# A change to a kernel

A Trainium2 kernel in raw Bass for eight cores. Each change is traced through the code before it is run; then its result is given, and at the end why.

## The inputs

From the reference program:

~~~python
D_MODEL = 1024
BATCH = 8
SEQ = 2048
DEPTH = 1
HEAD_DIM = 64
DIL_CONFIGS = ((128, 1), (512, 4), (2048, 16))
DIL_HEADS = 8
DIL_WIDTH = DIL_HEADS * HEAD_DIM
DIL_BLOCK = 64
NA_HEADS = 8
NA_WIDTH = NA_HEADS * HEAD_DIM
NA_ROWS_MAX = 8
NA_COLS = 16
GRID_W = 64
MEM_LEN = 256
MEM_HEADS = 4
MEM_HEAD_DIM = 128
MEM_WIDTH = MEM_HEADS * MEM_HEAD_DIM
ROPE_THETA = 500000.0
ROPE_DIM = HEAD_DIM // 4
N_BRANCH = 3
BRANCH_WIDTH = 512
EPS = 1e-6
NEG = -1e30
kernel_name = 'hybrid_dilated_neighbourhood_memory_block'
def setup_inputs(seed: int = 0) -> dict:
    key = jax.random.key(seed)
    ks = jax.random.split(key, 14)
    f32 = jnp.float32
    n_in = int(sum(_in_sizes()))
    def nrm(k, shape, scale):
        return jax.random.normal(k, shape, f32) * scale
    return {
        'x': nrm(ks[0], (BATCH, SEQ, D_MODEL), 1.0),
        'mem': nrm(ks[1], (BATCH, MEM_LEN, D_MODEL), 1.0),
        'pre_norm': 1.0 + nrm(ks[2], (DEPTH, D_MODEL), 0.05),
        'w_in': nrm(ks[3], (DEPTH, D_MODEL, n_in), D_MODEL ** -0.5),
        'merge_bias': nrm(ks[4], (DEPTH, N_BRANCH, D_MODEL), 0.1),
        'na_rpb': nrm(ks[5], (DEPTH, NA_HEADS, 2 * NA_ROWS_MAX - 1, 2 * NA_COLS - 1), 0.1),
        'mem_norm': 1.0 + nrm(ks[6], (DEPTH, D_MODEL), 0.05),
        'w_mem_kv': nrm(ks[7], (DEPTH, D_MODEL, 2 * MEM_WIDTH), D_MODEL ** -0.5),
        'w_branch_a': nrm(ks[8], (DEPTH, BRANCH_WIDTH, D_MODEL), BRANCH_WIDTH ** -0.5),
        'w_branch_b': nrm(ks[9], (DEPTH, BRANCH_WIDTH, D_MODEL), BRANCH_WIDTH ** -0.5),
        'w_branch_c': nrm(ks[10], (DEPTH, BRANCH_WIDTH, D_MODEL), BRANCH_WIDTH ** -0.5),
        'w_out': nrm(ks[11], (DEPTH, D_MODEL, D_MODEL), D_MODEL ** -0.5),
        'post_norm': 1.0 + nrm(ks[12], (DEPTH, D_MODEL), 0.05),
    }
~~~

## The kernel

This version passes the check below. Parts that the changes do not touch are left out, as marked.

~~~python
import numpy as np
import ml_dtypes
import concourse.bass as bass
import concourse.mybir as mybir
from concourse.bass_utils import run_bass_kernel_spmd
F32 = mybir.dt.float32
BF16 = mybir.dt.bfloat16
AF = mybir.ActivationFunctionType
ALU = mybir.AluOpType
S = 2048
D = 1024
NIN = 11264
DILS = (1, 4, 16)
OFF_B = 4608
OFF_CQ = 6144
AORD = ((0, 2, 1), (0, 2, 1))
OFF_GA = 6656
OFF_GB = 7168
OFF_GC = 7680
OFF_ML = 8192
EPS = 1e-6
NEG = -9984.0
NW = 8
NX = 8
NXO = 6
NON = 3
NPB = 4
NFIN = 3
NE = 23
NP = 12
SB, NB, DB = 2, 0, 1
DENSE = (4, 5, 6, 7)
MPAIR = ((4, 5), (6, 7), (2, 3), (0, 1))
def na_blocks():
    def seg(b, t, u0, u1, x):
        d0 = 2 * t - (8 * b + u0)
        return (t, u0, u1 - u0 + 1, (6 - d0) if x else (17 - d0))
# ... lines 38 to 61 left out
def band_steps(g):
    dil = DILS[g]
    L = S // dil
# ... lines 65 to 92 left out
    def __init__(self, engine):
        self.engine = engine
        self.passed = {}
    def wait_ge(self, sem, value):
        if value > self.passed.get(id(sem), 0):
            self.engine.wait_ge(sem, value)
            self.passed[id(sem)] = value
class Plan:
    def __init__(self):
        self.jobs = []
# ... lines 103 to 123 left out
        self.nd_free = (0, 0)
    def count(self, what, by=1):
        self.n[what] = self.n.get(what, 0) + by
        return self.n[what]
    def now(self, what):
        return self.n.get(what, 0)
    def add(self, kind, **at):
        at["kind"] = kind
        self.jobs.append(at)
        return at
    def turn(self, what, n):
        v = self.ring.get(what, 0)
        self.ring[what] = v + 1
        return v % n
    def later(self, slots, f):
        self.waiting.append([slots, f])
    def tick(self):
        due = [w for w in self.waiting if w[0] <= 1]
        self.waiting = [[s - 1, f] for s, f in self.waiting if s > 1]
        for _, f in due:
            f()
    def bank(self, hold=False):
        while True:
            b = DENSE[self.bank_ring % len(DENSE)]
            self.bank_ring += 1
            if b not in self.held:
                break
        if hold:
            self.held.add(b)
        return b
    def allow(self, limit, after=None):
        self.limit = limit
        self.issue(after)
    def issue(self, after=None):
        while self.issued < min(len(self.specs), self.limit) and self.free:
            j = self.issued
            s = self.slot[j] = self.free.pop(0)
            self.uses[s] += 1
            self.loaded[j] = 16 * self.uses[s]
            self.add("wload", spec=j, slot=s, freed=self.freed[s], after=after)
            self.issued += 1
    def weights(self, name):
        j = self.idx[name]
        assert j < self.issued, (name, j, self.issued)
        return dict(spec=j, slot=self.slot[j], loaded=self.loaded[j])
    def release(self, name, what="dg"):
        s = self.slot[self.idx[name]]
        self.free.append(s)
        self.freed[s] = (what, self.now(what))
        self.issue()
def build():
    nc = bass.Bass("TRN2", target_bir_lowering=False)
    def din(name, shape, dt=F32):
        return nc.dram_tensor(name, list(shape), dt, kind="ExternalInput").ap()
# ... lines 178 to 187 left out
    rpbg = din("rpbg", [128, 8, NE * 64])
# ... lines 189 to 191 left out
    out = nc.dram_tensor("out", [S, D], F32, kind="ExternalOutput").ap()
    scr_a = nc.dram_tensor("scr_a", [2, S], F32).ap()
    scr_f = nc.dram_tensor("scr_f", [NFIN, 1024], F32).ap()
    def sb(name, shape, dt):
        return nc.sbuf_tensor(name, list(shape), dt).__enter__()
# ... lines 197 to 217 left out
    psall = nc.psum_tensor("psall", [128, 8 * 512], F32).__enter__()
    arena = sb("arena", [128, 75264 // 2], BF16)
    def at(off, size, dt):
        v = arena[:, off // 2:(off + size) // 2]
        return v if dt is BF16 else v.bitcast(dt)
    def bank(i):
        return psall[:, i * 512:(i + 1) * 512]
# ... lines 225 to 253 left out
    def sem(name):
        return nc.semaphore(name).__enter__()
# ... lines 256 to 258 left out
    s_w = [sem("w_loaded%d" % i) for i in range(NW)]
    s_wb = sem("wb_loaded")
    s_rp = [sem("rp_loaded%d" % i) for i in range(2)]
# ... lines 262 to 267 left out
    S_ = {k: sem(k) for k in ("dg", "aev", "dev", "pa", "sc", "exp", "mask", "pv", "ae", "de", "arec", "frec", "rm",
# ... lines 269 to 277 left out
    P = Plan()
    def spec(name, ap, nch):
        P.idx[name] = len(P.specs)
        P.specs.append((ap, nch))
    def spec_in(name, c0):
        spec(name, w_in[:, c0:c0 + 256], 8)
# ... lines 284 to 314 left out
    P.allow(1)
    def group_start(kind, wname, hold=False, **a_):
        b = P.bank(hold)
        fa, fd = P.emptied[b]
        return dict(g=kind, w=P.weights(wname), bank=b, fa=fa, fd=fd, **a_)
    def group_done(j, aev=False, dev=False):
        j["dg"] = P.count("dg")
        P.held.discard(j["bank"])
        j["aev"] = P.count("aev") if aev else 0
        j["dev"] = P.count("dev") if dev else 0
        P.emptied[j["bank"]] = (j["aev"], j["dev"])
    subs = [(hf, g, jj) for hf in range(2) for g in AORD[hf] for jj in range(2)]
    def v_half(wname, slot, kp, u, tok, tiles, last, st):
        def f():
            if u == 0:
                st["j"] = group_start("v", wname, True, slot=slot, kp=kp, tok=[])
            j = st["j"]
            j["tok"].append(tok)
            P.add("mm", j=j, u=u, tiles=tiles)
            if u == 1:
                group_done(j, aev=True)
                j["vfree"] = P.v_free.get((slot, kp), 0)
                P.v_ready[slot, kp] = j["aev"]
                P.add("ev", j=j)
                if last:
                    P.release(wname)
        return f
    def v_halves(pi, kp):
        hf, g = pi // 3, AORD[pi // 3][pi % 3]
        dil = DILS[g]
        nbt = S // dil // 128
        st = {}
        l = []
        for u in range(2):
            r, mb = (2 * kp + u) // nbt, (2 * kp + u) % nbt
            t0 = dil * 128 * mb + r
            l.append(v_half("A%d%dv" % (hf, g), pi % 2, kp, u, (t0, dil), (t0 // 128, 1) if dil == 1 else (0, 16),
                            kp == 7, st))
        return l
    def v_group(pi, kp):
        l = v_halves(pi, kp)
        return lambda: (l[0](), l[1]())
    def vB_group(hf, kp):
        st = {}
        l = [v_half("B%dv" % hf, hf, kp, u, (128 * (2 * kp + u), 1), (0, 16), kp == 7, st) for u in range(2)]
        return lambda: (l[0](), l[1]())
    def qk_group(w, which, tb):
        if w < 12:
            hf, g, jj = subs[w]
            wname, dil = "A%d%d%s" % (hf, g, "qk"[which]), DILS[g]
        else:
            wname, dil, jj = "B%d%s" % ((w - 12) // 2, "qk"[which]), 1, (w - 12) % 2
        def f():
            j = group_start("qk", wname, jj=jj, which=which, tb=tb, slot=w % 3, dil=dil, free=P.qk_free.get(w % 3, 0))
            P.add("mm", j=j, u=0, tiles=(4 * tb, 4))
            group_done(j, aev=True)
            P.qk_ready[w, which, tb] = j["aev"]
            P.add("ev", j=j)
            if jj == 1 and tb == 3:
                P.release(wname)
        return f
    rot_of = [None, None]
    def rope_gather(w, which):
        i = P.turn("rot", 2)
        k = P.count("rot")
        r = dict(w=w, which=which, slot=w % 3, i=i, k=k, use=(k + 1) // 2, aev=P.qk_ready[w, which, 3],
                 g=subs[w][1], back=rot_of[i])
        r["back_n"] = 32 * P.count("back%d%d" % (r["slot"], which))
        rot_of[i] = r
        P.qk_ready[w, which] = r
        P.add("gather", j=r)
        return r
    def rope_chain(w, which, d1=2, d2=3):
        def f():
            r = rope_gather(w, which)
            P.later(d1, lambda: P.add("rot", j=r))
            P.later(d2, lambda: P.add("scatter", j=r))
        return f
    def both(a_, b_):
        return lambda: (a_(), b_())
    def qk_groups(w, which):
        l = [qk_group(w, which, tb) for tb in range(4)]
        if w < 12:
            l[3] = both(l[3], rope_chain(w, which))
        return l
    def km_chunk(hp):
        def f():
            j = group_start("km", "KM%d" % hp, hp=hp)
            P.add("mm", j=j, u=0, tiles=None)
            group_done(j, aev=True)
            P.n["km%d" % hp] = j["aev"]
            P.n["mem_dg"] = j["dg"]
            P.add("ev", j=j)
            P.release("KM%d" % hp)
        return f
    def vm_chunk(mt):
        def f():
            j = group_start("vm", "VM0", mt=mt, w2=P.weights("VM1"))
            P.add("mm", j=j, u=0, tiles=None)
            group_done(j, aev=True)
            P.n["vm"] = j["aev"]
            P.n["mem_dg"] = j["dg"]
            P.add("ev", j=j)
            if mt == 1:
                P.release("VM0")
                P.release("VM1")
        return f
    def gate_chunk(kind, jp, tb):
        wname = "G%s%d" % (kind, jp // 2)
        def f():
            j = group_start("gate" + kind, wname, jp=jp, tb=tb)
            P.add("mm", j=j, u=0, tiles=(4 * tb, 4))
            group_done(j, aev=True, dev=True)
            j["i"] = P.turn("gt", 2)
            j["free"] = P.gt_free[j["i"]]
            P.n["z%s%d_%d" % (kind, jp, tb)] = j["dev"]
            if kind == "A":
                j["pa"] = P.n["z_pa%d" % tb] = P.count("pa")
                j["za"] = P.now("za%d" % jp)
                P.gt_free[j["i"]] = (j["dev"], j["pa"])
            else:
                j["acc_pa"] = P.now("za%d" % (2 + jp // 2))
                P.gt_free[j["i"]] = (j["dev"], 0)
            P.add("ev", j=j)
            if jp % 2 == 1 and tb == 3:
                P.release(wname)
        return f
    qc_ready = {}
    qc_free = {}
    def cq_chunk(h, tb):
        wname = "CQ%d" % (h // 2)
        i = (4 * h + tb) % 4
        def f():
            j = group_start("cq", wname, h=h, tb=tb, i=i)
            P.add("mm", j=j, u=0, tiles=(4 * tb, 4))
            group_done(j, aev=True)
            j["qcfree"] = qc_free.get(i, 0)
            j["mem_dg"] = P.now("mem_dg")
            qc_ready[i] = j["aev"]
            P.add("ev", j=j)
            if h % 2 == 1 and tb == 3:
                P.release(wname)
        return f
    def bias_piece(pair, n):
        k = P.count("eb")
        i = (k - 1) % 2
        P.add("bias", pair=pair, w0=NP * (n // 2), w1=(NP, NE)[n // 2], h=n % 2, k=k, i=i, use=(k + 1) // 2, mask=P.now("mask_of%d" % (pair - 2)))
    def a_final(hf, jj):
        k = P.count("afin")
        r = dict(hf=hf, jj=jj, k=k, de=P.now("de"), sq=18)
        P.add("aden", j=r)
        P.later(1, lambda: P.add("arec", j=r))
        def prods():
            r["pa"] = P.count("pa", 4)
            P.n["za%d" % (2 * hf + jj)] = r["pa"]
            P.add("aprod", j=r)
        P.later(2, lambda: P.add("aback", j=r))
        P.later(4, prods)
    pend_pv = []
    def drain_pv(keep):
        while len(pend_pv) > keep:
            pend_pv.pop(0)()
    def step(**a_):
        j = dict(n=P.count("sc"), ip=P.turn("p", NPB), **a_)
        j["pfree"] = P.p_free[j["ip"]]
        return j
    def att_items(w):
        hf, g, jj = subs[w]
        vslot = (w // 2) % 2
        first_g = AORD[hf][0] == g
        last_g = AORD[hf][2] == g
        dil = DILS[g]
        steps, blocks, mi = band_steps(g)
        segs_of = {}
        for si, st in enumerate(steps):
            for ti, t in enumerate(st):
                for sg in t[4]:
                    segs_of.setdefault(sg[0], []).append((si, ti))
        pv_steps = [[] for _ in range(len(steps) + 1)]
        for bi, lst in segs_of.items():
            for (si, ti) in lst:
                tgt = si
                if bi > 0 and si == max(v_[0] for v_ in segs_of[bi - 1]) and dil == 1:
                    tgt = si + 1
                pv_steps[tgt].append((bi, si, ti))
        ptile = {}
        def s_part(si):
            st = steps[si]
            j = step(slot=w % 3, w=w, mms=[t[:4] for t in st], back=[P.qk_ready[w, which]["back_n"] for which in range(2)],
                     lo=st[0][3], hi=st[-1][3] + st[-1][2], mi=mi)
            P.qk_free[w % 3] = j["n"]
            ptile[si] = j
            P.add("score", j=j)
            def mask():
                j["mask"] = P.count("mask")
                P.add("mask", j=j)
            return mask
        def evict(bi, b0, bw, pv, last):
            r = dict(bi=bi, b0=b0, bw=bw, dil=dil, jj=jj, first=first_g, pv=pv, acc_pa=P.now("za%d" % jj) if hf else 0)
            if first_g:
                r["ae"] = P.count("ae", 2)
            else:
                r["ae"] = P.now("ae")
                r["de_before"] = P.now("de")
                r["de"] = P.count("de", 2)
            P.nd_free = (P.now("ae"), P.now("de"))
            P.add("acc", j=r)
            if last and last_g:
                P.later(1, lambda: a_final(hf, jj))
        def pv_part(si):
            work = sorted(pv_steps[si])
            for bi in sorted({v_[0] for v_ in work}):
                its = [(a, b) for (v_, a, b) in work if v_ == bi]
                allsegs = segs_of[bi]
                mms = []
                need_v = need_m = 0
                n = P.count("pv")
                for (s_, t_) in its:
                    kt, q0, nq, scol, segs = steps[s_][t_]
                    (_, bc, off, m_) = [v_ for v_ in segs if v_[0] == bi][0]
                    sj = ptile[s_]
                    mms.append((sj["ip"], kt, bc, scol + off, m_, (s_, t_) == allsegs[0], (s_, t_) == allsegs[-1]))
                    need_v = max(need_v, P.v_ready[vslot, kt // 2])
                    need_m = max(need_m, sj["mask"])
                    P.v_free[vslot, kt // 2] = n
                    P.p_free[sj["ip"]] = n
                P.add("pv", mms=mms, jj=jj, vslot=vslot, need_v=need_v, need_m=need_m, nd=P.nd_free, pv=n)
                if its[-1] == allsegs[-1]:
                    evict(bi, *blocks[bi], n, bi == len(blocks) - 1)
        n_pv = len(steps) + (1 if pv_steps[-1] else 0)
        return s_part, pv_part, len(steps), n_pv
    def run_window(w, dense):
        s_part, pv_part, nslots, n_pv = att_items(w)
        done = 0
        for n in range(nslots):
            drain_pv(1)
            mask = s_part(n)
            pend_pv.append(lambda n=n: pv_part(n))
            goal = (n + 1) * len(dense) // nslots
            half = done + max(1, (goal - done) // 2) if goal > done else done
            while done < half:
                dense[done]()
                done += 1
            mask()
            P.tick()
            while done < goal:
                dense[done]()
                done += 1
        if n_pv > nslots:
            pend_pv.append(lambda: pv_part(nslots))
    vh = [v_halves(0, kp) for kp in range(8)]
    todo = [(t + 2, vh[t // 2][t % 2]) for t in range(16)]
    for tb in range(4):
        for n, (w, which) in enumerate(((0, 0), (0, 1), (1, 0), (1, 1))):
            todo.append((4 * tb + 5 + n, qk_group(w, which, tb)))
    todo.sort(key=lambda e_: e_[0])
    for tt in range(NX):
        P.add("xload", tt=tt)
    did = 0
    AFTER = {2: 2, 4: 3, 9: 4, 12: 5, 14: 6}
    for it in range(20):
        if it < 18:
            P.add("xnorm", tt=it)
            if it + NX < 18:
                P.add("xload", tt=it + NX)
        if it in AFTER:
            P.allow(AFTER[it], after=it)
        if it == 15:
            P.allow(len(P.specs), after=15)
        if 1 <= it <= 18:
            P.add("xtrans", tt=it - 1)
        while did < len(todo) and todo[did][0] <= it:
            todo[did][1]()
            did += 1
    while did < len(todo):
        todo[did][1]()
        did += 1
    chains = []
    for w in range(2):
        rq = rope_gather(w, 0)
        chains.append(rq)
        rk = rope_gather(w, 1)
        if w == 0:
            for kp in range(6):
                v_group(1, kp)()
        for kind in ("rot", "scatter"):
            for r in (rq, rk):
                P.add(kind, j=r)
    for w in range(12):
        vl = []
        if w < 2:
            vl = [v_group(1, 6 + w)]
        elif w < 10:
            vl = [v_group(w // 2 + 1, 4 * (w % 2) + kp) for kp in range(4)]
        else:
            vl = [vB_group(0, 4 * (w % 2) + kp) for kp in range(4)]
            vl += [km_chunk(0), vm_chunk(0), vm_chunk(1)] if w == 10 else [km_chunk(1)]
        dense = qk_groups(w + 2, 0) + vl + qk_groups(w + 2, 1)
        if w == 11:
            for n in range(4):
                dense.insert(3 * n + 3, lambda n=n: bias_piece(0, n))
        run_window(w, dense)
    sc_c = float(128 ** -0.5)
    fin_free = [0] * NFIN
    fin_n = {}
    def fin(zkind, zj, tb, pv):
        i = P.turn("fin", NFIN)
        r = dict(zkind=zkind, zj=zj, tb=tb, i=i, free=fin_free[i], pv=pv, ae=P.count("ae"), de=P.count("de"),
                 z=P.n["z%s%d_%d" % (zkind, zj, tb)], frec=P.count("frec"))
        nd_ = 32 if zkind == "B" else 16
        r["back_before"] = fin_n.get(("back", i), 0)
        r["scr_n"] = fin_n[("scr", i)] = fin_n.get(("scr", i), 0) + 16
        for k in ("den", "back"):
            r[k + "_n"] = fin_n[(k, i)] = fin_n.get((k, i), 0) + nd_
        P.nd_free = (r["ae"], r["de"])
        assert r["free"] is not None
        fin_free[i] = None
        P.add("fin", j=r)
        def prod():
            fin_free[i] = P.n["z_pa%d" % tb] = P.count("pa")
            P.add("fprod", j=r)
        P.later(1, lambda: P.add("fden", j=r))
        P.later(2, lambda: (P.add("frec", j=r), P.add("fscr", j=r)))
        P.later(3, lambda: P.add("fback", j=r))
        P.later(4, prod)
    def b_items(pair, b):
        hf, jj, w = pair // 2, pair % 2, 12 + pair
        steps = nablocks[b]
        items = []
        for si, st in enumerate(steps):
            def item(si=si, st=st):
                need = max([P.qk_ready[w, 0, b]] + [P.qk_ready[w, 1, t // 4] for (t, _, _, _, _) in st])
                j = step(slot=w % 3, st=st, b=b, pair=pair, need=need, ncol=st[-1][4] + 64 * st[-1][2])
                P.qk_free[w % 3] = j["n"]
                P.add("scoreB", j=j)
                def mask():
                    j["mask"] = P.n["mask_of%d" % pair] = P.count("mask")
                    P.add("maskB", j=j)
                def pv():
                    n = P.count("pv")
                    tiles = {t // 2 for (t, _, _, _, _) in st}
                    P.add("pvB", j=j, si=si, last=si == len(steps) - 1, hf=hf, jj=jj, nd=P.nd_free, pv=n,
                          need_v=max(P.v_ready[hf, t] for t in tiles))
                    P.p_free[j["ip"]] = n
                    if si == len(steps) - 1:
                        fin("B", pair, b, n)
                return mask, pv
            items.append(item)
        return items
    def c_item(h, tb):
        def item():
            i = (4 * h + tb) % 4
            j = step(h=h, i=i, need=max(qc_ready[i], P.now("km%d" % (h // 2))))
            qc_free[i] = j["n"]
            P.add("scoreC", j=j)
            def pv():
                n = P.count("pv")
                P.add("pvC", j=j, h=h, nd=P.nd_free, pv=n, need_v=P.now("vm"))
                P.p_free[j["ip"]] = n
                fin("C", h, tb, n)
            return None, pv
        return item
    nablocks = na_blocks()
    for pair in range(4):
        w = 12 + pair
        qkl, vl, gal = [], [], []
        if pair < 2:
            qkl = qk_groups(w + 2, 0) + qk_groups(w + 2, 1)
            vl = [vB_group(1, 4 * pair + kp) for kp in range(4)]
        else:
            gal = [gate_chunk("A", 2 * (pair - 2) + n // 4, n % 4) for n in range(8)]
        for b in range(4):
            items = b_items(pair, b) + [c_item(pair, b)]
            dense = [cq_chunk(pair, b), gate_chunk("B", pair, b), gate_chunk("C", pair, b)]
            dense += qkl[2 * b:2 * b + 2] + vl[b:b + 1] + gal[2 * b:2 * b + 2]
            if pair < 3:
                dense.insert(2, lambda: bias_piece(pair + 1, b))
            done = 0
            for n, item in enumerate(items):
                drain_pv(1)
                mask, pv = item()
                pend_pv.append(pv)
                if mask is not None:
                    mask()
# ... lines 699 to 705 left out
    for nh in range(2):
        for nc4 in range(4):
            for tb in range(4):
                n = 0
                for b in range(3):
# ... lines 711 to 718 left out
                    if nh == 0 and nc4 == 0 and tb == 3 and b == 0:
                        assert not P.waiting
                    P.add("merge", nh=nh, nc4=nc4, tb=tb, b=b, n=n, ml=P.weights("ML%d%d%d" % (nh, b, nc4 // 2)),
                          wb=P.weights("WB%d" % b) if nh == 0 else None, z=P.now("z_pa%d" % tb))
# ... lines 723 to 731 left out
    def tensor_program(nc_):
        pe = Once(nc_.tensor)
        e = nc_.tensor
        def weights(w):
            pe.wait_ge(s_w[w["slot"]], w["loaded"])
            src, nch = P.specs[w["spec"]]
            return ring[w["slot"]][:, 0:nch * src.shape[1]].rearrange("p (c n) -> p c n", c=nch)
        def tokens_ready(t0, n):
            pe.wait_ge(s_hta, (t0 + n - 1) // 2 + 1)
            if t0 + n >= 2:
                pe.wait_ge(s_htd, (t0 + n) // 2)
        for a in P.jobs:
# ... lines 744 to 795 left out
            elif kind == "score":
# ... lines 797 to 800 left out
                for which in range(2):
                    pe.wait_ge(s_back[j["slot"]][which], j["back"][which])
                qT, kT = qk[j["slot"]]
                for (kt, q0, nq, scol) in j["mms"]:
# ... lines 805 to 834 left out
            elif kind == "pvB":
                j, jj = a["j"], a["jj"]
                pe.wait_ge(s_aev, a["need_v"])
                pe.wait_ge(s_mask, j["mask"])
                pe.wait_ge(s_ae, a["nd"][0])
                pe.wait_ge(s_de, a["nd"][1])
# ... lines 841 to 900 left out
        for tt in range(16):
# ... lines 902 to 914 left out
    def o_bank(tt):
        b0 = MPAIR[tt % 4][0]
        return psall[:, b0 * 512:(b0 + 2) * 512]
    def scalar_program(nc_):
# ... lines 919 to 922 left out
        for a in P.jobs:
            kind = a["kind"]
            if kind == "xnorm":
                tt, i, i3 = a["tt"], a["tt"] % NX, a["tt"] % 4
                ss, rs = stat[:, i3, 0:1], stat[:, i3, 1:2]
                act.wait_ge(s_x[i], 16 * (tt // NX + 1))
                if tt == 3:
                    act.wait_ge(s_set, 3)
                e.activation(out=sqs[i3], in_=xss[i], func=AF.Square, accum_out=ss).then_inc(s_sq, 1)
                act.wait_ge(s_sq, tt + 1)
                if tt >= 4:
                    act.wait_ge(s_rstd, tt - 3)
                e.activation(out=rs, in_=ss, func=AF.Sqrt, bias=epsT[:, 0:1], scale=1.0 / D).then_inc(s_rs, 1)
            elif kind == "xtrans" and a["tt"] % 2 == 0:
                tt = a["tt"]
                dst = hT[:, :, tt * 128:(tt + 1) * 128] if tt < 16 else memT[:, :, (tt - 16) * 128:(tt - 15) * 128]
                act.wait_ge(s_tr, tt + 1)
                e.activation(out=dst, in_=bank(SB).bitcast(BF16).rearrange("p (c t) -> p c t", c=8),
                             func=AF.Copy).then_inc(s_hta, 1)
            elif kind == "ev":
                j, g = a["j"], a["j"]["g"]
                act.wait_ge(s_dg, j["dg"])
                o = bank(j["bank"])
                if g == "v":
                    act.wait_ge(s_pv, j["vfree"])
                    e.activation(out=vAs[j["slot"]][:, 2 * j["kp"]:2 * j["kp"] + 2, :],
                                 in_=o.rearrange("p (u n) -> p u n", u=2), func=AF.Copy).then_inc(s_aev, 1)
                elif g == "qk":
                    act.wait_ge(s_sc, j["free"])
                    if j["slot"] == 2:
                        act.wait_ge(s_norm, 18)
                    dst, dil, tb = qk[j["slot"]][j["which"]], j["dil"], j["tb"]
                    if dil == 1:
                        dst = dst[:, tb * 512:(tb + 1) * 512]
                    else:
                        nm = 512 // dil
                        dst = dst.rearrange("p (r m) -> p m r", r=dil)[:, tb * nm:(tb + 1) * nm, :]
                        o = o.rearrange("p (m r) -> p m r", r=dil)
                    e.activation(out=dst, in_=o, func=AF.Copy).then_inc(s_aev, 1)
                elif g == "km":
                    e.activation(out=kmT[:, 2 * j["hp"]:2 * j["hp"] + 2, :], in_=o.rearrange("p (u n) -> p u n", u=2),
                                 func=AF.Copy).then_inc(s_aev, 1)
                elif g == "vm":
                    e.activation(out=vm[:, j["mt"], :], in_=o, func=AF.Copy).then_inc(s_aev, 1)
                elif g in ("gateA", "gateB", "gateC"):
                    act.wait_ge(s_dev, j["free"][0])
                    act.wait_ge(s_pa, j["free"][1])
                    act.wait_ge(s_rot, 24)
                    e.activation(out=gts[j["i"]], in_=o, func=AF.Tanh, scale=0.5).then_inc(s_aev, 1)
                elif g == "cq":
                    act.wait_ge(s_dg, j["mem_dg"])
                    act.wait_ge(s_sc, j["qcfree"])
                    e.activation(out=qcs[j["i"]], in_=o, func=AF.Copy).then_inc(s_aev, 1)
            elif kind in ("score", "scoreB", "scoreC"):
                j = a["j"]
                act.wait_ge(s_tr, 18)
                act.wait_ge(s_sc, j["n"])
                act.wait_ge(s_pv, j["pfree"])
                sv = psall[:, SB * 512:(SB + 2) * 512].rearrange("p (h x) -> p h x", h=2)
                lo, hi = (j["lo"], j["hi"]) if kind == "score" else (0, j["ncol"]) if kind == "scoreB" else (0, 512)
                e.activation(out=ps[j["ip"]][:, :, lo:hi], in_=sv[:, :, lo:hi], func=AF.Exp,
                             scale=sc_c if kind == "scoreC" else 0.125).then_inc(s_exp, 1)
            elif kind == "acc" and a["j"]["first"]:
                r = a["j"]
                act.wait_ge(s_norm, 18)
                act.wait_ge(s_pv, r["pv"])
                act.wait_ge(s_pa, r["acc_pa"])
                for acc, bk in ((accn, NB), (accd, DB)):
                    av, bv = block_views(acc, bk, r)
                    e.activation(out=av, in_=bv, func=AF.Copy).then_inc(s_ae, 1)
            elif kind == "bias":
                act.wait_ge(s_rp[a["i"]], 16 * a["use"])
                act.wait_ge(s_rot, 24)
                act.wait_ge(s_mask, a["mask"])
                e.activation(out=ebr[a["pair"] % 2][:, a["h"], a["w0"]:a["w1"], :],
                             in_=rps[a["i"]].rearrange("p (w q) -> p w q", q=64)[:, 0:a["w1"] - a["w0"], :],
                             func=AF.Exp).then_inc(s_eb, 1)
            elif kind == "fin":
# ... lines 1001 to 1005 left out
            elif kind == "merge":
# ... lines 1007 to 1011 left out
                e.activation(out=sgs[(n - 1) % 4], in_=bank(MPAIR[(n - 1) % 4][0]), func=AF.Sigmoid,
                             bias=mb_sb[:, b * 8 + nch:b * 8 + nch + 1]).then_inc(s_sig, 1)
        act.wait_ge(s_tt, 96)
        for tt in range(16):
# ... lines 1016 to 1022 left out
            if tt >= 2:
                act.wait_ge(s_ord, tt - 1)
            e.activation(out=stat2[:, 2 + i:3 + i], in_=stat2[:, i:i + 1], func=AF.Sqrt, bias=epsT[:, 0:1],
                         scale=1.0 / D).then_inc(s_ors, 1)
    def block_views(acc, bk, r):
        bi, b0, bw, dil, jj = r["bi"], r["b0"], r["bw"], r["dil"], r["jj"]
        if dil == 1:
            return acc[:, jj, b0:b0 + bw], bank(bk)[:, 0:bw]
        if dil == 4:
            return acc[:, jj, bi::4], bank(bk)
        return (acc[:, jj, :].rearrange("p (m r) -> p r m", r=16)[:, 4 * bi:4 * bi + 4, :],
                bank(bk).rearrange("p (r m) -> p r m", r=4))
    def vector_program(nc_):
# ... lines 1036 to 1038 left out
        e.memset(epsT[:, :], EPS).then_inc(s_set, 1)
        for a in P.jobs:
            kind = a["kind"]
            if kind == "xnorm":
# ... lines 1043 to 1071 left out
            elif kind == "rot":
                r = a["j"]
                ti = {0: 0, 1: 1, 2: 2}[r["g"]]
                dve.wait_ge(s_gat[r["i"]], 96 * r["use"])
                dve.wait_ge(c_sem["rope0" if ti == 0 else "rope1"], 16)
                dve.wait_ge(s_rot, r["k"] - 1)
# ... lines 1078 to 1081 left out
            elif kind == "mask":
                j = a["j"]
                dve.wait_ge(s_exp, j["n"])
                dve.wait_ge(c_sem["mask"], 16)
                n_ = j["hi"] - j["lo"]
                pv_ = ps[j["ip"]][:, :, j["lo"]:j["hi"]]
# ... lines 1088 to 1101 left out
            elif kind == "maskB":
                j = a["j"]
                pair = j["pair"]
                dve.wait_ge(s_exp, j["n"])
                dve.wait_ge(s_eb, 4 * pair + 4)
                for (t, u0, n, s0, off) in j["st"]:
                    pv_ = ps[j["ip"]][:, :, off:off + 64 * n].rearrange("p h (w q) -> p h w q", q=64)
# ... lines 1109 to 1148 left out
        for tt in range(16):
            scale_and_add(tt)
    def pool_program(nc_):
        pool = Once(nc_.gpsimd)
        e = nc_.gpsimd
        for a in P.jobs:
            kind = a["kind"]
            if kind == "wload":
                src, nch = P.specs[a["spec"]]
                s = a["slot"]
                if a["after"] is not None:
                    pool.wait_ge(s_x[a["after"] % NX], 16 * (a["after"] // NX + 1))
                pool.wait_ge(S_[a["freed"][0]], a["freed"][1])
                e.dma_start(out=ring[s][:, 0:nch * src.shape[1]].rearrange("p (c n) -> p c n", c=nch),
                            in_=src.rearrange("(c p) n -> p c n", p=128)).then_inc(s_w[s], 16)
            elif kind == "aprod":
                r = a["j"]
# ... lines 1166 to 1168 left out
                for tb in range(4):
                    sl = slice(tb * 512, (tb + 1) * 512)
                    e.tensor_tensor(out=za[:, 2 * r["hf"] + r["jj"], sl], in0=accn[:, r["jj"], sl], in1=accd[:, r["jj"], sl],
                                    op=ALU.mult).then_inc(s_pa, 1)
            elif kind == "ev" and a["j"]["g"] == "gateA":
                j = a["j"]
                z = za[:, j["jp"], j["tb"] * 512:(j["tb"] + 1) * 512]
# ... lines 1176 to 1184 left out
            elif kind == "wbload":
                pool.wait_ge(s_mask, end["mask"])
                pool.wait_ge(s_pa, end["pa"])
                pool.wait_ge(s_dev, end["dev"])
# ... lines 1189 to 1193 left out
                pool.wait_ge(s_tt, 3 * n - 1)
                if n > 1:
                    pool.wait_ge(s_y, n - 1)
                ta, tb_, tc = (tts[(3 * n - 3 + b) % 4] for b in range(3))
                e.tensor_tensor(out=uu, in0=ta, in1=tb_, op=ALU.add).then_inc(s_uu, 1)
                pool.wait_ge(s_uu, n)
                pool.wait_ge(s_tt, 3 * n)
                pool.wait_ge(s_sc, end["sc"])
                pool.wait_ge(s_pv, end["pv"])
                e.tensor_tensor(out=yT[:, a["nch"], sl], in0=uu, in1=tc, op=ALU.add).then_inc(s_y, 1)
    def sync_program(nc_):
        sp = Once(nc_.sync)
        e = nc_.sync
        for a in P.jobs:
            kind = a["kind"]
            if kind == "xload":
                tt, i = a["tt"], a["tt"] % NX
                if tt >= NX:
                    sp.wait_ge(s_norm, tt - NX + 1)
                src = x[tt * 128:(tt + 1) * 128, :] if tt < 16 else mem[(tt - 16) * 128:(tt - 15) * 128, :]
                e.dma_start(out=xss[i], in_=src).then_inc(s_x[i], 16)
                if tt == 0:
                    e.dma_start(out=ident[:, :], in_=c_ident[:, :]).then_inc(c_sem["ident"], 16)
                    e.dma_start(out=gbc, in_=g_pre[:, :]).then_inc(c_sem["gpre"], 16)
                if tt == 15:
                    e.dma_start(out=gbm, in_=g_mem[:, :]).then_inc(c_sem["gmem"], 16)
                if tt == 17:
                    e.dma_start(out=at(40960, 4096, F32).rearrange("p (k n) -> p k n", k=2),
                                in_=c_rope[:, 0:2, :]).then_inc(c_sem["rope0"], 16)
                    e.dma_start(out=maskA[:, :, :], in_=c_mask[:, :, :]).then_inc(c_sem["mask"], 16)
            elif kind == "gather":
                r = a["j"]
                src, i = qk[r["slot"]][r["which"]], r["i"]
                R, Rs = rots[i]
                sp.wait_ge(s_aev, r["aev"])
                if r["back"] is not None:
                    p_ = r["back"]
                    sp.wait_ge(s_rot, p_["k"])
                    sp.wait_ge(s_back[p_["slot"]][p_["which"]], p_["back_n"])
                for h in range(2):
                    o = 64 * h
                    e.dma_start(out=R[o:o + 64, :], in_=src[o:o + 16, :]).then_inc(s_gat[i], 16)
                    e.dma_start(out=Rs[o:o + 32, :], in_=src[o + 8:o + 16, :]).then_inc(s_gat[i], 16)
                    e.dma_start(out=Rs[o + 32:o + 64, :], in_=src[o:o + 8, :]).then_inc(s_gat[i], 16)
            elif kind == "scatter":
                r = a["j"]
                dst = qk[r["slot"]][r["which"]]
                sp.wait_ge(s_rot, r["k"])
                for h in range(2):
                    o = 64 * h
                    e.dma_start(out=dst[o:o + 16, :], in_=rots[r["i"]][0][o:o + 64, :]).then_inc(
                        s_back[r["slot"]][r["which"]], 16)
                if r["k"] == 4:
                    e.dma_start(out=at(45056, 8192, F32).rearrange("p (k n) -> p k n", k=4),
                                in_=c_rope[:, 2:6, :]).then_inc(c_sem["rope1"], 16)
                    e.dma_start(out=mb_sb[:, :], in_=mbias[:, :]).then_inc(c_sem["mb"], 16)
            elif kind == "aden":
                r = a["j"]
                sp.wait_ge(s_de, r["de"])
                sp.wait_ge(s_ascr, 16 * (r["k"] - 1))
                for h in range(2):
                    e.dma_start(out=cA[64 * h:64 * h + 64, :], in_=accd[64 * h:64 * h + 1, r["jj"], :]).then_inc(s_aden, 16)
            elif kind == "aback":
                r = a["j"]
                sp.wait_ge(s_arec, r["k"])
                sp.wait_ge(s_aback, 32 * (r["k"] - 1))
                e.dma_start(out=scr_a[:, :].rearrange("h (p c) -> (h p) c", p=64), in_=cA[:, :]).then_inc(s_ascr, 16)
                sp.wait_ge(s_ascr, 16 * r["k"])
                for h in range(2):
                    e.dma_start(out=accd[64 * h:64 * h + 64, r["jj"], :], in_=scr_a[h:h + 1, :].broadcast_to((64, S))
                                ).then_inc(s_aback, 16)
            elif kind == "bias":
                i = a["i"]
                sp.wait_ge(s_rot, 24)
                if a["k"] > 2:
                    sp.wait_ge(s_eb, a["k"] - 2)
                e.dma_start(out=rps[i][:, 0:64 * (a["w1"] - a["w0"])],
                            in_=rpbg[:, 2 * a["pair"] + a["h"], 64 * a["w0"]:64 * a["w1"]]).then_inc(s_rp[i], 16)
            elif kind == "fden":
                r = a["j"]
                i = r["i"]
                sp.wait_ge(s_ae, r["ae"])
                if r["zkind"] == "B":
                    for h in range(2):
                        e.dma_start(out=cB[i][64 * h:64 * h + 64, :], in_=dS[i][64 * h:64 * h + 1, :]).then_inc(s_fden[i], 16)
                else:
                    e.dma_start(out=cB[i][:, 0:4], in_=dS[i][0:1, :]).then_inc(s_fden[i], 16)
            elif kind == "fscr":
                r = a["j"]
                i = r["i"]
                n_ = 8 if r["zkind"] == "B" else 4
                sp.wait_ge(s_frec, r["frec"])
                sp.wait_ge(s_fback[i], r["back_before"])
                e.dma_start(out=scr_f[i:i + 1, 0:128 * n_].rearrange("o (p c) -> (o p) c", p=128),
                            in_=cB[i][:, 0:n_]).then_inc(s_fscr[i], 16)
            elif kind == "fback":
                r = a["j"]
                i = r["i"]
                sp.wait_ge(s_fscr[i], r["scr_n"])
                if r["zkind"] == "B":
                    for h in range(2):
                        e.dma_start(out=dS[i][64 * h:64 * h + 64, :],
                                    in_=scr_f[i:i + 1, 512 * h:512 * h + 512].broadcast_to((64, 512))).then_inc(s_fback[i], 16)
                else:
                    e.dma_start(out=dS[i], in_=scr_f[i:i + 1, 0:512].broadcast_to((128, 512))).then_inc(s_fback[i], 16)
            elif kind == "oload":
                sp.wait_ge(s_pa, end["pa"])
                sp.wait_ge(s_dev, end["dev"])
                sp.wait_ge(s_pv, end["pv"])
                e.dma_start(out=gpost, in_=g_post[:, :]).then_inc(c_sem["gpost"], 16)
                for tt in range(3):
                    xo_load(sp, e, tt)
        sp.wait_ge(s_mg, 96)
        for tt in range(3, NXO):
            xo_load(sp, e, tt)
        for tt in range(16):
            sp.wait_ge(s_fin, tt + 1)
            e.dma_start(out=out[tt * 128:(tt + 1) * 128, :], in_=ons[tt % NON]).then_inc(s_out[tt % NON], 16)
            if tt + NXO < 16:
                xo_load(sp, e, tt + NXO)
        for i in range(NON):
            sp.wait_ge(s_out[i], 16 * len(range(i, 16, NON)))
    def xo_load(sp, e, tt):
        e.dma_start(out=xos[tt % NXO], in_=x[tt * 128:(tt + 1) * 128, :]).then_inc(s_fx[tt % NXO], 16)
    tensor_program(nc)
# ... lines 1319 to 1323 left out
def host_consts():
# ... lines 1325 to 1331 left out
    d, t = (p % 64) // 4, p % 4
    for g, dil in enumerate(DILS):
        place = 512 * t[:, None] + np.arange(512)[None, :]
        length = S // dil
        pos = (dil * (place % length) + place // length).astype(np.float32)
        ang = pos * inv[d % 8][:, None]
        rope[:, 2 * g] = np.cos(ang)
        rope[:, 2 * g + 1] = np.sin(ang) * np.where(d < 8, -1.0, 1.0)[:, None]
    c["c_rope"] = rope
    k = np.arange(128)[:, None]
    q = np.arange(256)[None, :]
    band = ((q - 128 <= k) & (k <= q)).astype(np.float32)
    mask = np.stack([np.concatenate([band, band], axis=1), np.tile(band[:, 64:192], (1, 4))], axis=1)
    c["c_mask"] = mask.astype(bf)
    return c
def gather_rpb(rpb):
# ... lines 1348 to 1350 left out
    start = np.clip(qc - 8, 0, 48)
    ok = (kc[:, None] >= start[None, :]) & (kc[:, None] < start[None, :] + 16)
    dc = np.clip(kc[:, None] - qc[None, :], -15, 15) + 15
    outp = np.full((2, 64, 8, NE, 64), NEG, np.float32)
# ... lines 1355 to 1359 left out
_NC_CACHE = {}
# ... lines 1361 to 1383 left out
def kernel(x, mem, pre_norm, w_in, merge_bias, na_rpb, mem_norm, w_mem_kv, w_branch_a, w_branch_b, w_branch_c,
           w_out, post_norm):
    x = np.asarray(x)
    mem = np.asarray(mem)
    nc = build()
    maps = make_in_maps(x, mem, pre_norm, w_in, merge_bias, na_rpb, mem_norm, w_mem_kv, w_branch_a, w_branch_b,
                        w_branch_c, w_out, post_norm, list(range(8)))
    res = run_bass_kernel_spmd(nc, maps, core_ids=list(range(8)))
    return np.stack([np.asarray(r["out"], dtype=np.float32) for r in res.results], axis=0)
~~~

## The check

Each version is built for the chip and then run in the instruction-level simulator with its race detector on. The run must end, and the outputs must be finite and agree with the reference within bounds. A version can fail by a data race, a semaphore race, a deadlock, NaN or inf, wrong values, a read of memory that it has not written, or a refusal by the build. The simulator fills memory that was never written with NaN and refuses most reads of bytes that still belong to an earlier tile. The race detector takes semaphore waits and drains, with what follows from them, as order. Queue order serves between TensorE's matmuls and transposes, except in the row-tile case below; on another engine it does not order a compute instruction's write after an earlier compute instruction's read, whatever the distance. It also counts as data races, when nothing orders them, two engines on one PSUM bank and 32-partition quadrant, reads included; two matmuls from different row tiles of one tiling mode into one bank and quadrant; and two Pool instructions in which different Q7 cores both read or both write the same 16 partitions, the cores being counted from each operand's start partition. A wait on an engine's compute instruction covers its earlier compute instructions. Most reads of SBUF or PSUM bytes last written under another tensor's name are refused, padding included.

## Change 1, to the kernel above

~~~diff
--- before.py
+++ after.py
@@ -455,10 +455,16 @@
             if h % 2 == 1 and tb == 3:
                 P.release(wname)
         return f
+    def bias_load():
+        k = P.count("rp")
+        if k <= 16:
+            n = (k - 1) % 4
+            P.add("biasload", h=2 * ((k - 1) // 4) + n % 2, w0=NP * (n // 2), w1=(NP, NE)[n // 2], k=k, i=(k - 1) % 2)
     def bias_piece(pair, n):
         k = P.count("eb")
-        i = (k - 1) % 2
-        P.add("bias", pair=pair, w0=NP * (n // 2), w1=(NP, NE)[n // 2], h=n % 2, k=k, i=i, use=(k + 1) // 2, mask=P.now("mask_of%d" % (pair - 2)))
+        P.add("bias", pair=pair, w0=NP * (n // 2), w1=(NP, NE)[n // 2], h=n % 2, i=(k - 1) % 2, use=(k + 1) // 2,
+              mask=P.now("mask_of%d" % (pair - 2)))
+        bias_load()
     def a_final(hf, jj):
         k = P.count("afin")
         r = dict(hf=hf, jj=jj, k=k, de=P.now("de"), sq=18)
@@ -563,15 +569,24 @@
         if n_pv > nslots:
             pend_pv.append(lambda: pv_part(nslots))
     vh = [v_halves(0, kp) for kp in range(8)]
+    late = []
+    def evict_later(f):
+        def g():
+            n = len(P.jobs)
+            f()
+            late.extend(a_ for a_ in P.jobs[n:] if a_["kind"] == "ev")
+            P.jobs[n:] = [a_ for a_ in P.jobs[n:] if a_["kind"] != "ev"]
+        return g
     todo = [(t + 2, vh[t // 2][t % 2]) for t in range(16)]
-    for tb in range(4):
-        for n, (w, which) in enumerate(((0, 0), (0, 1), (1, 0), (1, 1))):
-            todo.append((4 * tb + 5 + n, qk_group(w, which, tb)))
+    todo += [(10 + 2 * tb, qk_group(0, 0, tb)) for tb in range(4)]
     todo.sort(key=lambda e_: e_[0])
-    for tt in range(NX):
+    for tt in range(3):
+        P.add("xload", tt=tt)
+    P.add("xgate", use=1)
+    for tt in range(3, NX):
         P.add("xload", tt=tt)
     did = 0
-    AFTER = {2: 2, 4: 3, 9: 4, 12: 5, 14: 6}
+    AFTER = {6: 2, 11: 3, 14: 4}
     for it in range(20):
         if it < 18:
             P.add("xnorm", tt=it)
@@ -579,31 +594,31 @@
                 P.add("xload", tt=it + NX)
         if it in AFTER:
             P.allow(AFTER[it], after=it)
-        if it == 15:
+        if it == 16:
             P.allow(len(P.specs), after=15)
         if 1 <= it <= 18:
             P.add("xtrans", tt=it - 1)
+        P.jobs.extend(late)
+        late.clear()
         while did < len(todo) and todo[did][0] <= it:
-            todo[did][1]()
+            evict_later(todo[did][1])()
             did += 1
-    while did < len(todo):
-        todo[did][1]()
-        did += 1
-    chains = []
-    for w in range(2):
-        rq = rope_gather(w, 0)
-        chains.append(rq)
-        rk = rope_gather(w, 1)
-        if w == 0:
-            for kp in range(6):
-                v_group(1, kp)()
-        for kind in ("rot", "scatter"):
-            for r in (rq, rk):
-                P.add(kind, j=r)
+        if it >= 17:
+            for tb in ((0, 1), (2,), (3,))[it - 17]:
+                evict_later(qk_group(0, 1, tb))()
+    P.jobs.extend(late)
+    chains = [rope_gather(0, which) for which in range(2)]
+    for which in range(2):
+        for n, f_ in enumerate(qk_groups(1, which)):
+            f_()
+            if n in (1, 3):
+                P.add(("rot", "scatter")[n // 2], j=chains[which])
+    for _ in range(3):
+        P.tick()
     for w in range(12):
         vl = []
         if w < 2:
-            vl = [v_group(1, 6 + w)]
+            vl = [v_group(1, 4 * w + kp) for kp in range(4)]
         elif w < 10:
             vl = [v_group(w // 2 + 1, 4 * (w % 2) + kp) for kp in range(4)]
         else:
@@ -611,8 +626,10 @@
             vl += [km_chunk(0), vm_chunk(0), vm_chunk(1)] if w == 10 else [km_chunk(1)]
         dense = qk_groups(w + 2, 0) + vl + qk_groups(w + 2, 1)
         if w == 11:
+            dense.insert(1, bias_load)
+            dense.insert(2, bias_load)
             for n in range(4):
-                dense.insert(3 * n + 3, lambda n=n: bias_piece(0, n))
+                dense.insert(2 * n + 6, lambda n=n: bias_piece(0, n))
         run_window(w, dense)
     sc_c = float(128 ** -0.5)
     fin_free = [0] * NFIN
@@ -956,8 +973,8 @@
                         dst = dst[:, tb * 512:(tb + 1) * 512]
                     else:
                         nm = 512 // dil
-                        dst = dst.rearrange("p (r m) -> p m r", r=dil)[:, tb * nm:(tb + 1) * nm, :]
-                        o = o.rearrange("p (m r) -> p m r", r=dil)
+                        dst = dst.rearrange("p (r m) -> p r m", r=dil)[:, :, tb * nm:(tb + 1) * nm]
+                        o = o.rearrange("p (m r) -> p r m", r=dil)
                     e.activation(out=dst, in_=o, func=AF.Copy).then_inc(s_aev, 1)
                 elif g == "km":
                     e.activation(out=kmT[:, 2 * j["hp"]:2 * j["hp"] + 2, :], in_=o.rearrange("p (u n) -> p u n", u=2),
@@ -1221,6 +1238,8 @@
                     e.dma_start(out=at(40960, 4096, F32).rearrange("p (k n) -> p k n", k=2),
                                 in_=c_rope[:, 0:2, :]).then_inc(c_sem["rope0"], 16)
                     e.dma_start(out=maskA[:, :, :], in_=c_mask[:, :, :]).then_inc(c_sem["mask"], 16)
+            elif kind == "xgate":
+                sp.wait_ge(s_w[0], 16 * a["use"])
             elif kind == "gather":
                 r = a["j"]
                 src, i = qk[r["slot"]][r["which"]], r["i"]
@@ -1262,13 +1281,13 @@
                 for h in range(2):
                     e.dma_start(out=accd[64 * h:64 * h + 64, r["jj"], :], in_=scr_a[h:h + 1, :].broadcast_to((64, S))
                                 ).then_inc(s_aback, 16)
-            elif kind == "bias":
+            elif kind == "biasload":
                 i = a["i"]
                 sp.wait_ge(s_rot, 24)
                 if a["k"] > 2:
                     sp.wait_ge(s_eb, a["k"] - 2)
                 e.dma_start(out=rps[i][:, 0:64 * (a["w1"] - a["w0"])],
-                            in_=rpbg[:, 2 * a["pair"] + a["h"], 64 * a["w0"]:64 * a["w1"]]).then_inc(s_rp[i], 16)
+                            in_=rpbg[:, a["h"], 64 * a["w0"]:64 * a["w1"]]).then_inc(s_rp[i], 16)
             elif kind == "fden":
                 r = a["j"]
                 i = r["i"]
~~~

### Trace

1. The hunks in order.
 - `bias_load`/`bias_piece`: splits the rpb load off into a `biasload` job (buffers `rps[0..1]`, semaphores `s_rp`, `s_eb`).
 - `late`/`evict_later`: prologue `ev` jobs are moved to the next iteration; `todo` now holds only `v` halves and `qk_group(0, 0, tb)`.
 - xload: three loads, an `xgate` job, then five loads (SP, `s_w[0]`).
 - `AFTER` is `{6: 2, 11: 3, 14: 4}` and the full allowance moves from iteration 15 to 16.
 - Prologue tail: k of window 0 at iterations 17 to 19; then `chains` for window 0 interleaved with `qk_groups(1, which)`; three ticks.
 - Window loop: windows 0 and 1 take four `v_group(1, ...)` each; bias inserts at w = 11.
 - ACT `qk` eviction: view order `p r m` in place of `p m r`.
 - SP: `xgate` and `biasload` branches.

2. Bias loads. Two `bias_load` calls give k = 1, 2; each of 16 pieces calls it again, giving k = 3..18, and `if k <= 16` drops the last two. For k = 5, n = 0 and h = 2, so the row is `rpbg[:, 2]`, equal to the old `2 * pair + h` for pair 1, piece 0. For k = 16, n = 3 and h = 7, w0 = 12, w1 = 23. The load for k = 3 waits `s_eb >= 1`, the ACT read of slot 0. In w = 11 the loads sit at dense indices 1 and 2, before the pieces. The load for k = 3 is added after bias piece 1 in job order. ACT piece n waits `s_rp[i] >= 16 * use`, whose load is two pieces ahead, so no cycle arises here.

3. Deferred evictions: could PE wait for a bank whose eviction ACT reaches only after a later transpose? The v groups start at iterations 2, 4, ..., 16 and finish one later; q groups fall at 10, 12, 14, 16. Banks go v0..v3 = 4, 5, 6, 7; v4 = 4, q0 = 5; v5 = 6, q1 = 7; v6 = 4, q2 = 5; v7 = 6, q3 = 7; k0 = 4, k1 = 5, k2 = 6, k3 = 7. The tightest reuse is k2 in bank 6 at iteration 18 after v7, finished at 17. Its `ev` is appended by `P.jobs.extend(late)` at iteration 18, before k2's `mm`. k0 at 17 follows v6, finished at 15 and evicted in the jobs of 16. The count order is also kept: q0 (aev 5) enters `late` at 10 and v4 (aev 6) at 11. `P.jobs.extend(late)` preserves that order.

4. `xgate`: SP waits `s_w[0] >= 16`. The first `wload` comes from `P.allow(1)` with `after=None` and a zero count in the usual start state, so Pool needs nothing from SP for it. The initial `free` list is left out; slot 0 for spec 0 is not printed. If slot 0 is first, the gate opens. A second load of that slot follows release of its weights after x tile 15, which SP loads after the gate, so the wait cannot meet a later increment.

5. `AFTER`. `qk_group(0, 0, 0)` at iteration 10 asserts that its weight is issued: limit 2 at iteration 6. The k groups at 17 have the full list. The spec order is left out, so the assertion cannot be settled further; v, q, k order satisfies it. Pool waits `s_x[6] >= 16`, `s_x[3] >= 32`, `s_x[6] >= 32`, each a completed load that `xnorm` also waits on before the slot's next load.

6. Prologue tail, by hand. `rope_gather(0, 0)`: `turn("rot", 2)` gives i = 0, k = 1, `back=rot_of[0]` = None, `back_n` = 32 * 1 = 32 on slot 0, which 0; then `rot_of[0]` is this record (R00). `rope_gather(0, 1)`: i = 1, k = 2, back None, `back_n` = 32; `rot_of[1]` = R01. Two `gather` jobs are now in the list.

7. Then `qk_groups(1, 0)`. Since 1 < 12, `l[3] = both(l[3], rope_chain(w, which))`. The loop calls n = 0, n = 1, then `P.add("rot", j=R00)`, since `("rot", "scatter")[0]`. Then n = 2, then n = 3. What does the n = 3 call add before the scatter?
 `f_()` runs the qk group for tb = 3 and then `rope_chain`'s `f`, whose first line is `r = rope_gather(w, which)`: i = 0, k = 3, `back=rot_of[0]` = R00, and `P.add("gather", j=r)` at once. Only its own rot and scatter are put off by `P.later`. After `f_()` returns, `P.add("scatter", j=R00)` follows. The list order for SP is gather(0,0), gather(0,1), gather(1,0), scatter(0,0).

8. SP walks the list in order. For gather(1,0), `p_` = R00 and the lines are `sp.wait_ge(s_rot, p_["k"])`, value 1, and `sp.wait_ge(s_back[p_["slot"]][p_["which"]], p_["back_n"])`, value 32 on `s_back[0][0]`. `s_rot` reaches 1: DVE does the rot of R00, added at n = 1, after the six gather DMAs of 16 (`s_gat[0] >= 96`). What raises `s_back[0][0]`? The only printed increment is the `scatter` branch on SP, `.then_inc(s_back[r["slot"]][r["which"]], 16)`, twice per scatter. The first scatter for slot 0, which 0 is scatter(0,0) itself, the next job on the same SP stream. Could `Once` skip the wait? It skips only when `value` is at most the passed one; no earlier SP wait on `s_back[0][0]` exists, because both first gathers have `back` None. The semaphore stands at 0 and SP waits for 32 on its own later instructions.

9. Does the earlier program avoid it? It added both gathers of window 0, then rot and scatter of both, and only then the gathers of window 1, so the scatter stood ahead of the wait. In the changed tail the same shape recurs for which = 1: gather(1,1) before scatter(0,1). The three later ticks come after both.

10. Consequence elsewhere: window 0's score waits `s_back[0][0]` on PE, so PE, ACT and DVE stop too. Nothing outside SP scatters.

11. Remaining places. The `p r m` view writes the same element pairs on both sides in another order (1 partition and 2 free dimensions), legal for ACT. The v groups of pair 1 are added in windows 0 and 1, with all eight added before window 2 reads them.

12. Ranking. The SP self-wait of steps 7 and 8 occurs on every schedule, in the prologue before the first attention step. The printed lines show no earlier unordered access, and the `biasload`, `p r m` and window changes lie beyond the stall or close. The forecast is a run that never ends: SP stands at `s_back[0][0] >= 32` while scatter(0,0) sits behind that wait.

Verdict before the run: it deadlocks (chance of passing: 3 in 100).

### Result

The version deadlocked.

~~~text
DeadlockException: Deadlock detected!
simulate(): machine quiescent with 5 timeline(s) still parked — deadlock:
  Core 0: SP waits for an instruction of its own.
  Core 0: SP is stuck at I-11013 (EventSemaphore, just before kernel.py:1254): rope_back00 (Sem130) is 0 and must be >= 32. SP I-11020 (DMACopy, kernel.py:1263) would add 16, but comes 7 instructions after this wait, on the same engine; 7 more instructions would add to it.
  Core 0: ACT is stuck at I-7453 (EventSemaphore, just before kernel.py:1000): sc (Sem159) is 0 and must be >= 1. PE I-504 (Matmult, kernel.py:823) would add 1, but comes 5 instructions after I-499, where PE is stuck; 175 more instructions would add to it.
  Core 0: PL is stuck at I-10521 (EventSemaphore, just before kernel.py:1179): dg (Sem155) is 24 and must be >= 40. PE I-514 (Matmult, kernel.py:810) would add 1, but comes 15 instructions after I-499, where PE is stuck; 235 more instructions would add to it.
  Core 0: DVE is stuck at I-9098 (EventSemaphore, just before kernel.py:1096): rope_gathered0 (Sem128) is 96 and must be >= 192. SP I-11014 (DMACopy, kernel.py:1254) would add 16, but comes 1 instruction after I-11013, where SP is stuck; 65 more instructions would add to it.
  Core 0: PE is stuck at I-499 (EventSemaphore, just before kernel.py:823): rope_back00 (Sem130) is 0 and must be >= 32. SP I-11020 (DMACopy, kernel.py:1263) would add 16, but comes 7 instructions after I-11013, where SP is stuck; 7 more instructions would add to it.
~~~

## Trying a fix

Steps 7 to 9 found it: SP I-11013, at 0 of 32 on rope_back00, is gather(1,0) waiting ahead of scatter(0,0), I-11020. PE waits there too; the rest follow. Each scatter must precede its `qk_groups` n = 3 call; moving it keeps the interleaving, for both `which`.

~~~diff
--- before.py
+++ after.py
@@ -612,6 +612,6 @@
         for n, f_ in enumerate(qk_groups(1, which)):
             f_()
-            if n in (1, 3):
-                P.add(("rot", "scatter")[n // 2], j=chains[which])
+            if n in (1, 2):
+                P.add(("rot", "scatter")[n - 1], j=chains[which])
     for _ in range(3):
         P.tick()
~~~

SP's order becomes gathers of window 0, scatter(0,0), gather(1,0), scatter(0,1), gather(1,1), so both `back` waits look to earlier instructions. The rots keep order k = 1 to 4, and the three ticks still place window 1's rots and scatters before window 0. No count or buffer changes. The risk is a fault in the windows or the `biasload` jobs, which the stalled run never reached; their waits look backward, so a pass is likely. Chance of passing: 86 in 100.

The patched version passed the check.

The patched version ran to its end, so the place of gather(1,0) ahead of scatter(0,0) was the fault. The message shows only that wait; gather(1,1) ahead of scatter(0,1) has the same shape by the code, and the patch moves both scatters. The feared second fault in the windows or the `biasload` jobs did not appear. The patch cures the fault and gives up only one `qk` group between each window-0 rotation and its scatter. The gate, the moved evictions and the bias split were tested only together, and the patched version was not run on a chip.

## Why change 1 failed

An engine that waits for a count which cannot be reached without an increment from its own later instruction never proceeds. The rule comes from the code and the message. A chip would hang too, since the increments are issued only after the wait. The kernel before the change was protected by adding both scatters of window 0 before window 1's gathers.

The trace in hindsight. The forecast was right, and steps 7 and 8 decided it. Step 9's account of the earlier order holds, and step 10's stall of PE, ACT and DVE is in the message; Pool, which step 10 does not list, stalls as well. Step 10's reason does not hold for DVE: the message has it waiting for `rope_gathered0` at 192, which the gather behind SP's wait would raise, and not for PE's score.

Step 4 rested on the left-out initial `free` list, and step 5 on the left-out spec order. The patched version keeps the gate and the `AFTER` limits, so under this check those doubts are settled. It also keeps the moved evictions of step 3 and the bias split of step 2, and passed with them.

To carry over. When jobs for one engine are interleaved anew, expand each closure into the jobs it adds at once, and check that every wait stands after those jobs of the same engine whose increments its count cannot do without. Later jobs may raise the same semaphore further.
